# A change to a kernel

A Trainium2 kernel in raw Bass. Each change is traced through the code before it is run; then its result is given, and at the end why.

## The inputs

From the reference program:

~~~python
D_MODEL = 1024
BATCH = 1
SEQ = 512
DEPTH = 2
DEC_BATCH = 8
DEC_SEQ = 1
PAST_LEN = 4096
PAGE_SIZE = 128
A_HEADS = 8
A_NOPE = 64
A_ROPE = 32
A_V = 64
A_Q_LORA = 384
A_KV_LORA = 256
ROPE_BASE = 10000.0
ATT_BLOCK = 128
SM_SCALE = (A_NOPE + A_ROPE) ** -0.5
B_HEADS = 4
B_DK = 128
B_DV = 128
B_CHUNK = 16
C_WIDTH = D_MODEL
C_KERNEL = 3
D_FF = ((8 * D_MODEL // 3 + 127) // 128) * 128
RMS_EPS = 1e-6
N_AB_LAYERS = (DEPTH + 1) // 2
N_C_LAYERS = DEPTH // 2
AB_SPLITS = (A_Q_LORA, A_KV_LORA, A_ROPE, B_HEADS * B_DK, B_HEADS * B_DK, B_HEADS * B_DV, B_HEADS * B_DV)
AB_IN = A_Q_LORA + A_KV_LORA + A_ROPE + 2 * B_HEADS * B_DK + 2 * B_HEADS * B_DV
AB_MIX = A_HEADS * A_V + B_HEADS * B_DV
kernel_name = 'hybrid_mla_hgrn2_shortconv_macaron_step'
_drawn_inputs = setup_inputs
def setup_inputs(seed: int = 0) -> dict:
    key = jax.random.key(seed)
    ks = jax.random.split(key, 24)
    f32 = jnp.float32
    n_pages = PAST_LEN // PAGE_SIZE
    n_pool = (DEC_BATCH * n_pages * 5) // 4
    def w(k, shape, fan_in):
        return jax.random.normal(k, shape, f32) * (fan_in ** -0.5)
    def gain(k, shape):
        return 1.0 + 0.05 * jax.random.normal(k, shape, f32)
    page_table = jax.random.permutation(ks[6], n_pool)[:DEC_BATCH * n_pages].reshape(DEC_BATCH, n_pages).astype(jnp.int32)
    return {
        'x_prompt': jax.random.normal(ks[0], (BATCH, SEQ, D_MODEL), f32),
        'x_sample': jax.random.normal(ks[1], (DEC_BATCH, DEC_SEQ, D_MODEL), f32),
        'cache_ckv': jax.random.normal(ks[2], (N_AB_LAYERS, n_pool, PAGE_SIZE, A_KV_LORA), f32),
        'cache_kpe': jax.random.normal(ks[3], (N_AB_LAYERS, n_pool, PAGE_SIZE, A_ROPE), f32),
        'state_hgrn': 0.5 * jax.random.normal(ks[4], (N_AB_LAYERS, DEC_BATCH, B_HEADS, B_DK, B_DV), f32),
        'state_conv': jax.random.normal(ks[5], (N_C_LAYERS, DEC_BATCH, C_KERNEL - 1, C_WIDTH), f32),
        'page_table': page_table,
        'norm_g': gain(ks[7], (DEPTH, 3, D_MODEL)),
        'final_norm_g': gain(ks[8], (D_MODEL,)),
        'w_ffn_gate': w(ks[9], (DEPTH, 2, D_MODEL, D_FF), D_MODEL),
        'w_ffn_up': w(ks[10], (DEPTH, 2, D_MODEL, D_FF), D_MODEL),
        'w_ffn_down': w(ks[11], (DEPTH, 2, D_FF, D_MODEL), D_FF),
        'w_in_ab': w(ks[12], (N_AB_LAYERS, D_MODEL, AB_IN), D_MODEL),
        'g_q_lora': gain(ks[13], (N_AB_LAYERS, A_Q_LORA)),
        'g_kv_lora': gain(ks[14], (N_AB_LAYERS, A_KV_LORA)),
        'w_uq': w(ks[15], (N_AB_LAYERS, A_Q_LORA, A_HEADS * (A_NOPE + A_ROPE)), A_Q_LORA),
        'w_ukv': w(ks[16], (N_AB_LAYERS, A_KV_LORA, A_HEADS * (A_NOPE + A_V)), A_KV_LORA),
        'hgrn_lower_bound': 0.1 * jax.random.normal(ks[17], (DEPTH + 1, B_HEADS * B_DK), f32),
        'g_hgrn_out': gain(ks[18], (N_AB_LAYERS, B_DV)),
        'w_out_ab': w(ks[19], (N_AB_LAYERS, AB_MIX, D_MODEL), AB_MIX),
        'w_in_c': w(ks[20], (N_C_LAYERS, D_MODEL, 3 * C_WIDTH), D_MODEL),
        'w_conv_c': w(ks[21], (N_C_LAYERS, C_KERNEL, C_WIDTH), C_KERNEL),
        'w_out_c': w(ks[22], (N_C_LAYERS, C_WIDTH, D_MODEL), C_WIDTH),
    }
def setup_inputs(seed=0):
    import zlib
    import numpy as np
    out = dict(_drawn_inputs(seed))
    spreads = {}
    factors = {'cache_ckv': 2.826, 'cache_kpe': 5.191, 'g_q_lora': 8.0}
    for name, (base, spread) in spreads.items():
        noise = np.random.default_rng([zlib.crc32(name.encode()), seed]).standard_normal(out[name].shape)
        drawn = base * np.exp(spread * noise) if base else spread * noise
        out[name] = jnp.asarray(drawn.astype(out[name].dtype))
    for name, factor in factors.items():
        out[name] = (out[name] * factor).astype(out[name].dtype)
    return out
~~~

## The kernel

This version passes the check below. Parts that the changes do not touch are left out, as marked.

~~~python
from contextlib import ExitStack
import numpy as np
import concourse.bass as bass
from concourse import mybir
from concourse.alu_op_type import AluOpType as ALU
F32 = mybir.dt.float32
F32R = mybir.dt.float32r
I32 = mybir.dt.int32
ACT = mybir.ActivationFunctionType
AX = mybir.AxisListType
P = 128
D_MODEL, SEQ, BATCH_D, D_FF = 1024, 512, 8, 2816
NT = SEQ + BATCH_D
HALF = NT // 2
KC = D_MODEL // P
FC = D_FF // P
HEADS, NOPE, ROPE, VDIM, Q_LORA, KV_LORA = 8, 64, 32, 64, 384, 256
QC, CC = Q_LORA // P, KV_LORA // P
BH, DK = 4, 128
CHUNK = 16
PAGE, PAGES, POOL = 128, 32, 320
SM_SCALE = (NOPE + ROPE) ** -0.5
EPS = 1e-6
# ... lines 24 to 32 stand in the diff
AB_UNITS = 22
C_CQ, C_CKV, C_KPE, C_F, C_Q, C_I, C_G = 0, 3, 5, 6, 10, 14, 18
UQ_UNITS, UKV_UNITS = 3, 2
C_UNITS = 3 * KC
PHASES = [("first", 2 * EARLY, 2 * EARLY), ("down0a", DOWN_UNITS, KC), ("down0b", DOWN_UNITS, KC),
# ... lines 38 to 48 left out
class Call:
    def __init__(self, no, part, g0):
        self.no, self.part, self.g0 = no, part, g0
        self.pairs = range(EARLY // 2 if no == 0 else 0, SPLIT) if part == 0 else range(SPLIT, FPAIRS)
        self.end = g0 + 2 * len(self.pairs)
        self.n = U0[f"down{no}{'ab'[part]}"]
# ... lines 55 to 61 stand in the diff
for _no in range(4):
    for _part in range(2):
        CALLS.append(Call(_no, _part, CALLS[-1].end if CALLS else 0))
N_GROUPS = CALLS[-1].end
CALL_OF = {(c.no, c.part): c for c in CALLS}
def chunks_of(n):
    for no in range(4):
        for part in range(2):
# ... lines 70 to 78 left out
CH_BLK = P // CHUNK
# ... lines 80 to 85 left out
SR = (KV_LORA + ROPE) // SK
S_W = SK * P
# ... lines 88 to 100 left out
PLAIN = (1, 4)
PIECES = {0: 0, 1: 16, 2: 32, 3: 44, 4: 56, 5: 72}
SUMS_NO = {0: 0, 2: 1, 3: 2, 5: 3}
# ... lines 104 to 106 left out
G_NORM, G_FINAL, G_Q, G_KV, G_LB, G_OUT, G_CONV, G_W = 0, 48, 56, 59, 61, 73, 74, 98
def build(nc, dram):
    ctx = ExitStack()
    with ctx:
        sems = {}
        def S(name):
            if name not in sems:
                sems[name] = ctx.enter_context(nc.semaphore(name))
            return sems[name]
# ... lines 116 to 122 left out
        TOK = NT * 4
# ... lines 124 to 126 left out
        w_hi = [tile(f"w_hi{i}", [P, 8, P], F32R) for i in range(3)]
        w_lo = [tile(f"w_lo{i}", [P, 8, P], F32R) for i in range(3)]
        at_t = top[0]
# ... lines 130 to 133 left out
        gain = tile("gain", [P, G_W])
# ... lines 135 to 144 left out
        at_e = at_h + 60 * TOK
        def tiles_at(start, *specs):
            out = []
            for name, shape, *dt in specs:
                out.append(tile(name, shape, dt[0] if dt else F32, offset=start))
                end = start + int(np.prod(shape[1:])) * 4
                assert end <= nc.sbuf_usable_end, (name, end, nc.sbuf_usable_end)
                start = (end + 31) // 32 * 32
# ... lines 153 to 173 stand in the diff
        assert RING * JOB * KV_LORA * 4 <= 8 * TOK
        z_i, kd = tiles_at(R(16), ("z_i", [P, BH, NT]), ("kd", [P, BH, SEQ]))
        z_g, ke = tiles_at(R(24), ("z_g", [P, BH, NT]), ("ke", [P, BH, SEQ]))
        st4, st5, st6, st7 = tiles_at(R(28), *[(f"st{i}", [P, BH, P]) for i in range(4, BATCH_D)])
        m_hi, m_lo = tiles_at(R(16), ("m_hi", [P, KC, NT], F32R), ("m_lo", [P, KC, NT], F32R))
        z_q, = tiles_at(R(32), ("z_q", [P, BH, NT]))
        v_t, = tiles_at(R(32), ("v_t", [P, BLOCKS, HEADS * VDIM]))
# ... lines 181 to 232 left out
        ckv_s, o_sb, mx_rep, p_own0, p_own1, own_s = tiles_at(
            at_kpe + TOK, ("ckv_s", [P, CC, BATCH_D]), ("o_sb", [P, CC * P]), ("mx_rep", [P, P]), ("p_own0", [P, CG]),
            ("p_own1", [P, CG]), ("own_s", [P, BATCH_D]))
        assert (CC * BATCH_D + CC * P + P + 2 * CG + BATCH_D) * 4 <= TOK
        p_own = [p_own0, p_own1]
# ... lines 238 to 244 stand in the diff
        half = [slice(0, HALF), slice(HALF, NT)]
        def pair(g, hf):
            return bank[2 * turn(g) + hf][:, 0:HALF]
        def split_hi(n0, step=None):
            n = n0 if step is None else n0 + step
            slot = n0 % 3
            nc.scalar.wait_ge(S(f"w_loaded{slot}"), 16 * (n0 // 3 + 1) + (0 if step is None else step.loads))
            before = call_before(n0) if step is None else None
            if before:
                nc.scalar.wait_ge(S("p_done"), 7 * (before.end - 1) + SLOT_FREE[n0 - before.n])
            elif step is not None or n0 >= 3:
                nc.scalar.wait_ge(S("half_done"), 2 * n - 4)
            w = chunks_of(n0)
            nc.scalar.activation(w_hi[slot][:, 0:w, :], raw[slot][:, 0:w, :], ACT.Copy).then_inc(S("w_hi_done"), 1)
        def split_lo(n0, step=None):
            n = n0 if step is None else n0 + step
            slot = n0 % 3
# ... lines 262 to 267 stand in the diff
        S2, S1, S3, S4 = (slice(4 * k, 4 * k + 4) for k in range(4))
        def pair_source(g, i):
            return w_sum[:, SUM_PAIR[i], :] if i else w_raw[g % 2][:, 8:16, :]
        def pair_hi(call, g, i):
            if g == call.g0:
                nc.scalar.wait_ge(S("half_done"), 2 * (call.n + i) - 4)
            else:
                nc.scalar.wait_ge(S("p_done"), 7 * (g - 1) + SLOT_FREE[i])
            if i == 0:
                nc.scalar.wait_ge(S(f"w_first_loaded{g % 2}"), 16 * (g // 2 + 1))
            else:
# ... lines 279 to 293 stand in the diff
                nc.vector.wait_ge(S("w_summed"), 3 * g + 1)
                nc.vector.tensor_tensor(w_sum[:, S2, :], w_sum[:, S1, :], w[:, W11, :], ALU.add).then_inc(S("w_summed"), 1)
            else:
                nc.vector.wait_ge(S("w_summed"), 3 * g + 2)
                nc.vector.tensor_tensor(w_sum[:, S4, :], w_sum[:, S2, :], w[:, W12, :], ALU.add).then_inc(S("w_summed"), 1)
        def behind_hi(call, g, i):
            if g + 1 < call.end:
# ... lines 301 to 303 left out
        def behind_lo(call, g, i):
            if g + 1 < call.end:
                pair_lo(call, g + 1, i)
            else:
                split_lo(call.n + i)
# ... lines 309 to 323 left out
        def multiply_half(slot, g, hf, moving, chunks, first, last, wait_chunk=None):
            out = pair(g, hf)
            for t, c in enumerate(chunks):
# ... lines 327 to 329 left out
                wh, wl = w_hi[slot][:, t, :], w_lo[slot][:, t, :]
                nc.tensor.matmul(out, wh, xh, start=first and t == 0, stop=False)
                nc.tensor.matmul(out, wh, xl, start=False, stop=False)
                mm = nc.tensor.matmul(out, wl, xh, start=False, stop=last and t == len(chunks) - 1)
            mm.then_inc(S("half_done"), 1)
        def multiply(slot, g, moving, chunks, first, last, wait_chunk=None):
            for hf in range(2):
                multiply_half(slot, g, hf, moving, chunks, first, last, wait_chunk)
# ... lines 338 to 343 left out
        def norm_sum(res, hfs=(0, 1)):
# ... lines 345 to 353 left out
        def exponential(out, n):
            nc.scalar.wait_ge(S("log_taken"), n + 1)
            nc.scalar.activation(out, out, ACT.Exp, scale=-0.5).then_inc(S("factor"), 1)
        def norm_factor(res, hfs=(0, 1)):
# ... lines 358 to 366 left out
        def chunk_act(res, d, dd, split=True, hfs=(0, 1)):
            sums = split and res not in PLAIN
            for hf in hfs:
# ... lines 370 to 373 left out
                scale = gain[:, bass.ds(G_NORM + 8 * res + dd, 1)]
                if split and res in PLAIN:
                    nc.scalar.activation(h_hi[:, dd, half[hf]], src, ACT.Copy, scale=scale).then_inc(S("h_hi_done"), 1)
                    square(res, d, dd, hf)
                elif sums and dd % 2:
                    nc.scalar.activation(b2_hi[:, dd // 2, half[hf]], src, ACT.Copy, scale=scale).then_inc(S("h_hi_done"), 1)
                elif sums and hf == 0:
                    nc.scalar.activation(b11_hi[:, dd // 2, :], src, ACT.Copy, scale=scale).then_inc(S("h_hi_done"), 1)
# ... lines 382 to 388 left out
        def square(res, d, dd, hf):
            to = acc if isinstance(d, int) and d == 0 else t2
            if not res and d >= 2:
                nc.scalar.wait_ge(S("squares_added"), 2 * (d - 2) + hf + 1)
            nc.scalar.activation(to[:, half[hf]], x[:, dd, half[hf]], ACT.Square).then_inc(S("squared"), 1)
# ... lines 394 to 426 stand in the diff
            sums = split and res not in PLAIN
            scale = gain[:, bass.ds(G_NORM + 8 * res + dd, 1)]
            for hf in hfs:
                if split and res in PLAIN:
                    nc.vector.wait_ge(S("h_hi_done"), PIECES[res] + 2 * dd + hf + 1)
                    nc.vector.scalar_tensor_tensor(h_lo[:, dd, half[hf]], x[:, dd, half[hf]], scale,
                                                   h_hi[:, dd, half[hf]], op0=ALU.mult, op1=ALU.subtract) \
                        .then_inc(S("h_lo_done"), 1)
                    add_square(res, d, dd, hf)
                elif sums and (dd % 2 or hf == 0):
                    hi, lo = (t[:, dd // 2, half[hf]] for t in (b2_hi, b2_lo)) if dd % 2 else (t[:, dd // 2, :] for t in (b11_hi, b11_lo))
# ... lines 438 to 452 left out
        def add_residual(res, dd, g, n_done, scaled, hfs=(0, 1)):
# ... lines 454 to 460 left out
            for hf in hfs:
                xs = x[:, dd, half[hf]]
                nc.vector.wait_ge(S("drained"), 2 * g[1] + hf + 1)
                nc.vector.tensor_tensor(xs, xs, t1[:, half[hf]], ALU.add).then_inc(S("x_added"), 1)
# ... lines 465 to 519 left out
        def load_job(eng, kind, k, page_numbers):
# ... lines 521 to 524 left out
            to, rows, lo, width = (low, SR, low * S_W, S_W) if kind == "s" else (0, PAGE, P * S_W, KV_LORA)
# ... lines 526 to 536 left out
        def page_numbers(eng, k, jobs):
            _, values = nc.values_load_multi_w_load_instructions(
# ... lines 539 to 542 left out
        def _(sp):
            def load(n):
                w = chunks_of(n)
                if n >= 3:
                    sp.wait_ge(S("w_lo_done"), n - 2)
                sp.dma_start(raw[n % 3][:, 0:w, :].rearrange("p c m -> p (c m)"), dram["w"][n][:, 0:w * P]).then_inc(S(f"w_loaded{n % 3}"), 16)
# ... lines 549 to 560 stand in the diff
                load_groups(CALL_OF[no, 0])
                for n in range(DOWN_UNITS):
                    load(U0[f"down{no}a"] + n)
                load_groups(CALL_OF[no, 1])
                for n in range(DOWN_UNITS):
                    load(U0[f"down{no}b"] + n)
            sp.dma_start(gain[:], dram["gain"]).then_inc(S("gain_loaded"), 16)
            load(0)
            for c in range(0, KC, 2):
                sp.dma_start(x[:, c:c + 2, :], dram["x"][:, c:c + 2, :]).then_inc(S(f"x_loaded{c}"), 16)
            load(1)
            load(2)
            sp.dma_start(cst[:], dram["cst"]).then_inc(S("cst_loaded"), 16)
            sp.dma_start(pages[:], dram["pages"]).then_inc(S("pages_loaded"), 16)
# ... lines 575 to 579 left out
            sp.wait_ge(S("pages_ready"), 1)
# ... lines 581 to 585 left out
            sp.wait_ge(S("half_done"), 2 * U0["ukv"])
            for k in range(COLG, S_JOBS + LAG):
# ... lines 588 to 591 left out
                if k >= LAG and (k - LAG) % 4 == 3:
                    if k - LAG == RING - 1:
                        sp.wait_ge(S("q_lat_mm"), 1)
# ... lines 595 to 597 left out
            sp.wait_ge(S("half_done"), 2 * (U0["ab_out"] + 1))
# ... lines 599 to 603 left out
            for hf in range(2):
                for d in range(0, KC, 2):
                    sp.wait_ge(S("y_ready"), KC * hf + d + 2)
                    sp.dma_start(dram["y"][:, d:d + 2, half[hf]], x[:, d:d + 2, half[hf]]).then_inc(S("y_stored"), 16)
            sp.wait_ge(S("y_stored"), 16 * KC)
        @block.gpsimd
        def _(pool):
# ... lines 611 to 617 left out
            pool.dma_start(dram["k_pe"], k_pe[NOPE:NOPE + ROPE, :]).then_inc(S("k_pe_stored"), 16)
# ... lines 619 to 672 left out
        def _(act):
# ... lines 674 to 679 left out
            def first_pair():
                for f in range(EARLY):
# ... lines 682 to 692 left out
                    for hf in range(2):
                        act.wait_ge(S("drained"), 4 * f + 2 + hf + 1)
                        act.activation(a_hi[:, f, half[hf]], t3[:, half[hf]], ACT.Copy).then_inc(S("rounded"), 1)
                    round_sums(0, 2 * f + 1)
            def columns(no, part):
                call = CALL_OF[no, part]
                def rounded(g):
                    act.wait_ge(S("scaled"), g + 1)
                    if g % 2:
                        at = 2 * (call.pairs[(g - call.g0) // 2] % SPLIT)
                        act.activation(a_hi[:, at:at + 2, :], up[:], ACT.Copy).then_inc(S("rounded"), 1)
                    else:
                        act.activation(gate[:], gate[:], ACT.Silu).then_inc(S("rounded"), 1)
                for g in range(call.g0, call.end):
                    one, two, _ = call.banks[(g - call.g0) % 2]
                    act.wait_ge(S("p_done"), 7 * g + 1)
                    if g == call.g0:
# ... lines 710 to 724 stand in the diff
                        norm_factor(FFN_READS[no])
                rounded(call.end - 1)
            def down(no, part):
# ... lines 728 to 750 left out
            def ab_in():
# ... lines 752 to 756 left out
                for u in range(AB_UNITS):
# ... lines 758 to 762 left out
                    if u in (6, 8):
                        k = (u - 6) // 2
                        to, width = ((acc, Q_LORA), (t3, KV_LORA))[k]
# ... lines 766 to 770 left out
                    if u == 8:
                        for c in range(QC):
                            act.wait_ge(S("cq_scaled"), c + 1)
                            act.activation(cq_hi[:, c, :], z_mla[:, c, :], ACT.Copy).then_inc(S("cq_hi_done"), 1)
# ... lines 775 to 777 left out
                    if u == 10:
                        act.wait_ge(S("ckv_ready"), CC)
                        act.activation(ckv_hi[:], ckv, ACT.Copy).then_inc(S("ckv_hi_done"), 1)
# ... lines 781 to 1003 left out
        def _(dve):
# ... lines 1005 to 1014 left out
            def first_pair():
                factor_ready(0)
                for f in range(EARLY):
# ... lines 1018 to 1033 left out
                    for hf in range(2):
                        dve.wait_ge(S("rounded"), 4 * f + 2 + hf + 1)
                        dve.tensor_tensor(a_lo[:, f, half[hf]], t3[:, half[hf]], a_hi[:, f, half[hf]], ALU.subtract).then_inc(S("a_lo_done"), 1)
                    sums_rest(0, 2 * f + 1)
# ... lines 1038 to 1044 stand in the diff
                    else:
                        if g == call.g0 and part == 0:
                            factor_ready(FFN_READS[no])
                        dve.tensor_tensor(gate[:], gate[:], r[:].unsqueeze(1).to_broadcast([P, 2, NT]), ALU.mult).then_inc(S("scaled"), 1)
                def rest(g):
# ... lines 1050 to 1090 stand in the diff
                name = f"down{no}{'ab'[part]}"
                n0, g0, res = U0[name], G0[name], FFN_READS[no] + 1
                last = no == 3 and part == 1
                for d in range(KC - last):
# ... lines 1095 to 1097 left out
                    add_residual(res, d, (g0 + d, g0 + d), both_halves(n0 + 2 * d + 1), scaled=True)
# ... lines 1099 to 1108 left out
            def last_column():
                d, n, g = KC - 1, U0["down3b"] + 2 * (KC - 1), G0["down3b"] + KC - 1
                done = 2 * n + 2, 2 * n + 4
                def scaled(hf, chunks):
                    dve.wait_ge(S("factor"), factors_before(6) + hf + 1)
                    dve.wait_ge(S("x_added"), X_ADDED[6] + 2 * KC - 1 + hf)
                    for c in chunks:
                        dve.scalar_tensor_tensor(x[:, c, half[hf]], x[:, c, half[hf]], gain[:, G_FINAL + c:G_FINAL + c + 1], r[:, half[hf]],
                                                 op0=ALU.mult, op1=ALU.mult).then_inc(S("y_ready"), 1)
# ... lines 1118 to 1133 left out
            def ab_in():
# ... lines 1135 to 1142 left out
                def gates(u):
# ... lines 1144 to 1148 left out
                    if u == 9:
                        dve.wait_ge(S("cq_scaled"), QC)
                        dve.wait_ge(S("cq_hi_done"), QC)
                        dve.tensor_tensor(cq_lo[:], z_mla[:, 0:QC, :], cq_hi[:], ALU.subtract).then_inc(S("cq_lo_done"), QC)
# ... lines 1153 to 1204 left out
                def own_rows():
                    own = slice(SEQ, NT)
# ... lines 1207 to 1333 left out
            def hgrn():
# ... lines 1335 to 1357 left out
                for m in range(HG):
                    h, b = divmod(m, BLOCKS)
                    dve.wait_ge(S("state_mm"), m + 1)
                    for c in range(CH_BLK):
                        e = CH_BLK * m + c
                        kv = bank[2 + c // 4][:, (c % 4) * P:(c % 4 + 1) * P]
                        to = s_ring[:, (e + 1) % (2 * CH_BLK), :]
# ... lines 1365 to 1406 left out
                for n, units_of in enumerate(STATE_SETS):
                    dve.wait_ge(S("kv_mm"), n + 1)
                    for i, (h, late) in enumerate(units_of):
                        if h == 0:
                            dve.wait_ge(S(f"st_loaded{late}"), 16 * HALF_B)
                        for b in range(late * HALF_B, (late + 1) * HALF_B):
                            at = (b - late * HALF_B) * P
                            last = dve.scalar_tensor_tensor(st[b][:, h, :], st[b][:, h, :], f_s[:, h, b:b + 1], bank[i][:, at:at + P],
# ... lines 1415 to 1538 left out
            for k in range(3):
                dve.tensor_tensor(lb[:, k, :], logit[k], lb[:, 3, :], ALU.subtract).then_inc(S("lb_step"), 1)
            split_lo(0)
            for i, (d, hf) in enumerate(first_pieces):
                dve.wait_ge(S(f"x_loaded{d // 2 * 2}"), 16)
                dve.wait_ge(S("h_hi_done"), i + 1)
                hi, lo = first_chunk(d, hf)
                dve.scalar_tensor_tensor(lo, x[:, d, half[hf]], gain[:, G_NORM + d:G_NORM + d + 1],
                                         hi, op0=ALU.mult, op1=ALU.subtract).then_inc(S("h_lo_done"), 1)
# ... lines 1548 to 1555 left out
            dve.tensor_tensor(lb[:, 3, :], lb[:, 0, :], lb[:, 1, :], ALU.add).then_inc(S("lb_step"), 1)
            dve.wait_ge(S("lb_step"), 6)
            dve.tensor_tensor(lb[:, 3, :], lb[:, 3, :], lb[:, 2, :], ALU.add).then_inc(S("lb_step"), 1)
# ... lines 1559 to 1563 left out
            dve.tensor_scalar(lb[:, 3, :], lb[:, 2, :], -1.0, 1.0, ALU.mult, ALU.add).then_inc(S("lb_step"), 1)
# ... lines 1565 to 1580 left out
        def _(pe):
            mm = nc.tensor.matmul
# ... lines 1583 to 1596 left out
            def columns(no, part):
                call, res = CALL_OF[no, part], FFN_READS[no]
                def piece_made(k, i):
# ... lines 1600 to 1612 stand in the diff
                    last.then_inc(S("p_done"), 1)
                def b11(i):
                    return b11_hi[:, i, :], b11_lo[:, i, :]
                def b21(i):
                    return b2_hi[:, i, half[0]], b2_lo[:, i, half[0]]
                def b22(i):
                    return b2_hi[:, i, half[1]], b2_lo[:, i, half[1]]
                def summed(k):
# ... lines 1621 to 1648 stand in the diff
                name = f"down{no}{'ab'[part]}"
                call, n0, g0 = CALL_OF[no, part], U0[name], G0[name]
# ... lines 1651 to 1657 stand in the diff
                for d in range(KC - (no == 3 and part == 1)):
                    group_free(g0 + d)
                    for u in range(DOWN_U):
                        unit_ready(n0 + 2 * d + u)
                        if d == 0:
                            pe.wait_ge(S("a_lo_done"), 2 * EARLY + call.end // 2 - (2 if part and u == 0 else 1))
                        multiply((n0 + 2 * d + u) % 3, g0 + d, a_chunk, DOWN_IN[part][u * width:(u + 1) * width],
                                 u == 0, u == DOWN_U - 1, (first_unit, last_pair)[u] if d == 0 else None)
            def ffn(no):
                for part in range(2):
                    columns(no, part)
                    down(no, part)
            def last_column():
                n, g = U0["down3b"] + 2 * (KC - 1), G0["down3b"] + KC - 1
                width = len(DOWN_IN[1]) // DOWN_U
# ... lines 1673 to 1726 left out
            def queries():
                n0, g0 = U0["uq"], G0["uq"]
                pe.wait_ge(S("cq_lo_done"), QC)
                for h in range(HEADS):
# ... lines 1731 to 1734 left out
                    for hf in range(2):
                        out = pair(g0 + h, hf)
                        for c in range(QC):
                            u, t = divmod(QC * h + c, 8)
                            wh, wl = w_hi[(n0 + u) % 3][:, t, :], w_lo[(n0 + u) % 3][:, t, :]
# ... lines 1740 to 1937 left out
            def keys():
# ... lines 1939 to 1943 left out
                for j in range(HEADS // 2):
                    for c in range(CC):
                        out, xh, xl = bank[j][:], ckv_hi[:, c, 0:SEQ], ckv_lo[:, c, 0:SEQ]
                        wh, wl = (w[c][k][:, j, :] for k in range(2))
# ... lines 1948 to 1953 left out
                for t in range(BLOCKS):
                    tok = slice(t * P, (t + 1) * P)
                    pe.wait_ge(S("k_kept"), 3 * (t + 1))
                    for c in range(CC):
                        out, xh, xl = bank[t][:], ckv_hi[:, c, tok], ckv_lo[:, c, tok]
                        wh, wl = (w[c][k][:, HEADS // 2:HEADS, :] for k in range(2))
                        mm(out, xh, wh, start=c == 0, stop=False)
                        one = mm(out, xl, wh, start=False, stop=False)
# ... lines 1962 to 2045 left out
        part = np.zeros((KC, DOWN_U, P, 8, P), w.dtype)
# ... lines 2047 to 2060 left out
def lay_out(i):
# ... lines 2062 to 2072 left out
    gate, up, _ = ffns[0]
# ... lines 2074 to 2080 left out
    gain = np.zeros((P, G_W), np.float32)
# ... lines 2082 to 2141 left out
~~~

## The check

Each version is built for the chip and then run in the instruction-level simulator with its race detector on. The run must end, and the outputs must be finite and agree with the reference within bounds. A version can fail by a data race, a semaphore race, a deadlock, NaN or inf, wrong values, a read of memory that it has not written, or a refusal by the build. The simulator fills memory that was never written with NaN and refuses most reads of bytes that still belong to an earlier tile. The race detector takes semaphore waits and drains, with what follows from them, as order. Queue order serves between TensorE's matmuls and transposes, except in the row-tile case below; on another engine it does not order a compute instruction's write after an earlier compute instruction's read, whatever the distance. It also counts as data races, when nothing orders them, two engines on one PSUM bank and 32-partition quadrant, reads included; two matmuls from different row tiles of one tiling mode into one bank and quadrant; and two Pool instructions in which different Q7 cores both read or both write the same 16 partitions, the cores being counted from each operand's start partition. A wait on an engine's compute instruction covers its earlier compute instructions. Most reads of SBUF or PSUM bytes last written under another tensor's name are refused, padding included.

## Change 1, to the kernel above

~~~diff
--- before.py
+++ after.py
@@ -24,9 +24,9 @@
 NEG = -1e30
 UNIT = 8 * P
 FPAIRS = FC // 2
-SPLIT = 7
+SPLIT = 6
 A_SLOTS = 2 * SPLIT
-DOWN_IN = ([*range(12)], [12, 13, *range(8)])
+DOWN_IN = ([*range(12)], [*range(10)])
 DOWN_U = 2
 DOWN_UNITS = KC * DOWN_U
 EARLY = 4
@@ -55,7 +55,7 @@
         self.groups = G0[f"down{no}{'ab'[part]}"]
         last, ahead = turn(self.groups - 1), turn(self.groups)
         other = 3 - last - ahead
-        self.banks = ((2 * other, 2 * ahead, 2 * other + 1), (2 * last, 2 * ahead + 1, 2 * last + 1))
+        self.banks = ((2 * other, 2 * other + 1, 2 * ahead), (2 * last, 2 * last + 1, 2 * ahead + 1))
     def slot(self, i):
         return (self.n + i) % 3
 CALLS = []
@@ -153,21 +153,22 @@
             return out
         def R(n):
             return at_h + n * TOK
-        sum_hi, sum_lo, b11_hi, b11_lo = tiles_at(R(0), ("sum_hi", [P, KC // 2, 3, HALF], F32R), ("sum_lo", [P, KC // 2, 3, HALF], F32R),
-                                                  ("b11_hi", [P, KC // 2, HALF], F32R), ("b11_lo", [P, KC // 2, HALF], F32R))
-        b2_hi, b2_lo, sum4 = tiles_at(R(44), ("b2_hi", [P, KC // 2, NT], F32R), ("b2_lo", [P, KC // 2, NT], F32R),
-                                      ("sum4", [P, KC // 2, HALF]))
-        a_hi, = tiles_at(R(16), ("a_hi", [P, A_SLOTS, NT], F32R))
-        a_lo, = tiles_at(R(30), ("a_lo", [P, A_SLOTS, NT], F32R))
-        b12_hi, b12_lo = tiles_at(R(24), ("b12_hi", [P, KC // 2, HALF], F32R), ("b12_lo", [P, KC // 2, HALF], F32R))
-        xg, sums = tiles_at(R(38), ("xg", [P, 2, HALF]), ("sums", [P, 3, HALF]))
+        sum_hi, sum_lo = tiles_at(R(0), ("sum_hi", [P, KC // 2, 4, HALF], F32R), ("sum_lo", [P, KC // 2, 4, HALF], F32R))
+        a_hi, a_lo = tiles_at(R(16), ("a_hi", [P, A_SLOTS, NT], F32R), ("a_lo", [P, A_SLOTS, NT], F32R))
+        b12_hi, b12_lo, xg_first, = tiles_at(R(32), ("b12_hi", [P, KC // 2, HALF], F32R), ("b12_lo", [P, KC // 2, HALF], F32R),
+                                             ("xg_first", [P, 2, HALF]))
+        sums, = tiles_at(R(38), ("sums", [P, 4, HALF]))
+        w4_hi, w4_lo = tiles_at(R(40), ("w4_hi", [P, 4, P], F32R), ("w4_lo", [P, 4, P], F32R))
+        b11_lo, b2_hi, b2_lo, b11_hi = tiles_at(R(42), ("b11_lo", [P, KC // 2, HALF], F32R), ("b2_hi", [P, KC // 2, NT], F32R),
+                                                ("b2_lo", [P, KC // 2, NT], F32R), ("b11_hi", [P, KC // 2, HALF], F32R))
         w_sum, = tiles_at(R(54), ("w_sum", [P, 16, P]))
-        w_raw0, w_raw1, p6 = tiles_at(R(58), ("w_raw0", [P, 16, P]), ("w_raw1", [P, 16, P]), ("p6", [P, HALF]))
+        w_raw0, w_raw1 = tiles_at(R(58), ("w_raw0", [P, 16, P]), ("w_raw1", [P, 16, P]))
         w_raw = [w_raw0, w_raw1]
         gate, = tiles_at(at_kpe, ("gate", [P, 2, NT]))
-        up, = tiles_at(at_t + TOK, ("up", [P, 2, NT]))
-        kept, = tiles_at(at_t, ("kept", [P, 2, HALF]))
-        p1, p15 = kept[:, 0, :], kept[:, 1, :]
+        kept, = tiles_at(at_t, ("kept", [P, 3, HALF]))
+        up, = tiles_at(at_t + 3 * TOK // 2, ("up", [P, 2, NT]))
+        xg, = tiles_at(at_t + 2 * TOK, ("xg", [P, 2, HALF]))
+        p6, p1, p15 = (kept[:, k, :] for k in range(3))
         q_t, = tiles_at(R(0), ("q_t", [P, HEADS, NT]))
         v_raw = tiles_at(R(8), *[(f"v_raw{i}", [P, JOB, KV_LORA]) for i in range(RING)])
         w_uk, = tiles_at(R(8) + 4 * JOB * KV_LORA * 4, ("w_uk", [NOPE, HEADS, KV_LORA]))
@@ -238,7 +239,8 @@
         s_all, p_t = tiles_at(at_t, ("s_all", [P, S_COLS]), ("p_t", [P, S_COLS]))
         assert 2 * S_COLS * 4 <= 4 * TOK
         v_ext, c_tail, c_last = tiles_at(R(36), ("v_ext", [P, 2 + NT]), ("c_tail", [P, KC, 2]), ("c_last", [P, KC, BATCH_D]))
-        bank = [ctx.enter_context(nc.psum_tensor(f"bank{i}", [P, 512], F32)) for i in range(8)]
+        banks = ctx.enter_context(nc.psum_tensor("banks", [P, 8, 512], F32))
+        bank = [banks[:, i, :] for i in range(8)]
         ident = cst[:, C_IDENT:C_IDENT + P]
         ones = cst[:, C_ONES:C_ONES + P]
         sel = cst[:, C_SEL:C_SEL + P]
@@ -262,6 +264,8 @@
             w = chunks_of(n0)
             nc.vector.wait_ge(S("w_hi_done"), n + 1)
             nc.vector.tensor_tensor(w_lo[slot][:, 0:w, :], raw[slot][:, 0:w, :], w_hi[slot][:, 0:w, :], ALU.subtract).then_inc(S("w_lo_done"), 1)
+        def between_banks(i, j):
+            return banks[:, i:j + 1:j - i, 0:HALF] if i < j else banks[:, i:(j - 1 if j else None):j - i, 0:HALF]
         SLOT_FREE = (2, 4, 6)
         SUM_PAIR = (None, slice(0, 8), slice(8, 16))
         W21, W22, W11, W12 = (slice(4 * k, 4 * k + 4) for k in range(4))
@@ -279,15 +283,23 @@
                 nc.scalar.wait_ge(S("w_summed"), 3 * g + i + 1)
             nc.scalar.activation(w_hi[call.slot(i)][:], pair_source(g, i), ACT.Copy).then_inc(S("pair_hi_done"), 1)
         def pair_lo(call, g, i):
-            nc.vector.wait_ge(S("pair_hi_done"), 3 * g + i + 1)
+            nc.vector.wait_ge(S("pair_hi_done"), 4 * g + i + 1)
             nc.vector.tensor_tensor(w_lo[call.slot(i)][:], pair_source(g, i), w_hi[call.slot(i)][:], ALU.subtract).then_inc(S("pair_lo_done"), 1)
+        def w4_high(g):
+            nc.scalar.wait_ge(S(f"w_second_loaded{g % 2}"), 16 * (g // 2 + 1))
+            if g:
+                nc.scalar.wait_ge(S("p_done"), 7 * g)
+            nc.scalar.activation(w4_hi[:], w_raw[g % 2][:, W22, :], ACT.Copy).then_inc(S("pair_hi_done"), 1)
+        def w4_low(g):
+            nc.vector.wait_ge(S("pair_hi_done"), 4 * g + 4)
+            nc.vector.tensor_tensor(w4_lo[:], w_raw[g % 2][:, W22, :], w4_hi[:], ALU.subtract).then_inc(S("pair_lo_done"), 1)
         def weight_sums(g, part):
             w = w_raw[g % 2]
             if part == 0:
                 nc.vector.wait_ge(S(f"w_first_loaded{g % 2}"), 16 * (g // 2 + 1))
                 nc.vector.wait_ge(S(f"w_second_loaded{g % 2}"), 16 * (g // 2 + 1))
                 if g:
-                    nc.vector.wait_ge(S("pair_lo_done"), 3 * g)
+                    nc.vector.wait_ge(S("pair_lo_done"), 4 * g - 1)
                 nc.vector.tensor_tensor(w_sum[:, 4:12, :].rearrange("p (k c) m -> p k c m", k=2),
                                         w[:, W21, :].unsqueeze(1).to_broadcast([P, 2, 4, P]),
                                         w[:, 4:12, :].rearrange("p (k c) m -> p k c m", k=2), ALU.add).then_inc(S("w_summed"), 1)
@@ -394,33 +406,36 @@
         def scale_half(res, dd):
             n = 4 * SUMS_NO[res] + dd // 2
             if n:
-                nc.scalar.wait_ge(S("sums_made"), 6 * (n - 1) + 4)
-            nc.scalar.activation(xg[:, dd % 2, :], x[:, dd, half[1]], ACT.Copy, scale=gain[:, G_NORM + 8 * res + dd:G_NORM + 8 * res + dd + 1]) \
+                nc.scalar.wait_ge(S("sums_made"), 7 * (n - 1) + 4)
+            nc.scalar.activation((xg if res else xg_first)[:, dd % 2, :], x[:, dd, half[1]], ACT.Copy, scale=gain[:, G_NORM + 8 * res + dd:G_NORM + 8 * res + dd + 1]) \
                 .then_inc(S("x_scaled"), 1)
         def round_sums(res, dd):
-            n, i, which = 4 * SUMS_NO[res] + dd // 2, dd // 2, SUMS_OF[dd % 2]
-            nc.scalar.wait_ge(S("sums_made"), 6 * n + (4 if dd % 2 else 1))
-            nc.scalar.activation(sum_hi[:, i, which, :], sums[:, which, :], ACT.Copy).then_inc(S("x_scaled"), 1)
-        SUMS_OF = (slice(0, 1), slice(1, 3))
+            n, i = 4 * SUMS_NO[res] + dd // 2, dd // 2
+            for which in SUMS_OF[dd % 2]:
+                nc.scalar.wait_ge(S("sums_made"), 7 * n + (1, None, 4, 5)[which.stop - 1])
+                nc.scalar.activation(sum_hi[:, i, which, :], sums[:, which, :], ACT.Copy).then_inc(S("x_scaled"), 1)
+        SUMS_OF = ((slice(0, 1),), (slice(1, 3), slice(3, 4)))
         def token_sums(res, dd):
-            n, i = 4 * SUMS_NO[res] + dd // 2, dd // 2
+            n = 4 * SUMS_NO[res] + dd // 2
             own = x[:, dd, half[0]]
             scale = gain[:, G_NORM + 8 * res + dd:G_NORM + 8 * res + dd + 1]
-            nc.vector.wait_ge(S("x_scaled"), 4 * n + 1 + 2 * (dd % 2))
+            scaled = xg if res else xg_first
+            nc.vector.wait_ge(S("x_scaled"), 5 * n + 1 + 2 * (dd % 2))
             if dd % 2 == 0:
                 if n:
-                    nc.vector.wait_ge(S("sums_made"), 6 * n)
-                nc.vector.scalar_tensor_tensor(sums[:, 0, :], own, scale, xg[:, 0, :], op0=ALU.mult, op1=ALU.subtract).then_inc(S("sums_made"), 1)
+                    nc.vector.wait_ge(S("sums_made"), 7 * n)
+                nc.vector.scalar_tensor_tensor(sums[:, 0, :], own, scale, scaled[:, 0, :], op0=ALU.mult, op1=ALU.subtract).then_inc(S("sums_made"), 1)
                 return
-            nc.vector.wait_ge(S("sums_made"), 6 * n + 2)
-            nc.vector.tensor_tensor(sums[:, 1, :], sums[:, 0, :], xg[:, 1, :], ALU.add).then_inc(S("sums_made"), 1)
-            nc.vector.tensor_tensor(sums[:, 2, :], xg[:, 0, :], xg[:, 1, :], ALU.subtract).then_inc(S("sums_made"), 1)
-            nc.vector.wait_ge(S("sums_made"), 6 * n + 3)
-            nc.vector.scalar_tensor_tensor(sum4[:, i, :], own, scale, sums[:, 1, :], op0=ALU.mult, op1=ALU.subtract).then_inc(S("sums_made"), 1)
+            nc.vector.wait_ge(S("sums_made"), 7 * n + 2)
+            nc.vector.tensor_tensor(sums[:, 1, :], sums[:, 0, :], scaled[:, 1, :], ALU.add).then_inc(S("sums_made"), 1)
+            nc.vector.tensor_tensor(sums[:, 2, :], scaled[:, 0, :], scaled[:, 1, :], ALU.subtract).then_inc(S("sums_made"), 1)
+            nc.vector.wait_ge(S("sums_made"), 7 * n + 3)
+            nc.vector.scalar_tensor_tensor(sums[:, 3, :], own, scale, sums[:, 1, :], op0=ALU.mult, op1=ALU.subtract).then_inc(S("sums_made"), 1)
         def sums_rest(res, dd):
-            n, i, which = 4 * SUMS_NO[res] + dd // 2, dd // 2, SUMS_OF[dd % 2]
-            nc.vector.wait_ge(S("x_scaled"), 4 * n + 2 + 2 * (dd % 2))
-            nc.vector.tensor_tensor(sum_lo[:, i, which, :], sums[:, which, :], sum_hi[:, i, which, :], ALU.subtract).then_inc(S("sums_made"), 1)
+            n, i = 4 * SUMS_NO[res] + dd // 2, dd // 2
+            for which in SUMS_OF[dd % 2]:
+                nc.vector.wait_ge(S("x_scaled"), 5 * n + (2, None, 4, 5)[which.stop - 1])
+                nc.vector.tensor_tensor(sum_lo[:, i, which, :], sums[:, which, :], sum_hi[:, i, which, :], ALU.subtract).then_inc(S("sums_made"), 1)
         def b_count(res, dd, hf):
             return PIECES[res] + 3 * (dd // 2) + dd % 2 + hf + 1
         def chunk_dve(res, d, dd, split=True, hfs=(0, 1)):
@@ -549,12 +564,12 @@
             def load_groups(call):
                 for g in range(call.g0, call.end):
                     if g >= 2:
-                        sp.wait_ge(S("pair_lo_done"), 3 * (g - 2) + 1)
+                        sp.wait_ge(S("pair_lo_done"), 4 * (g - 2) + 1)
                         sp.wait_ge(S("w_summed"), 3 * (g - 2) + 3)
                     sp.dma_start(w_raw[g % 2][:, 8:16, :].rearrange("p c m -> p (c m)"), dram["w_group"][g][:, UNIT:2 * UNIT]) \
                         .then_inc(S(f"w_first_loaded{g % 2}"), 16)
                     if g >= 2:
-                        sp.wait_ge(S("p_done"), 7 * (g - 1))
+                        sp.wait_ge(S("pair_lo_done"), 4 * (g - 2) + 4)
                     sp.dma_start(w_raw[g % 2][:, 0:8, :].rearrange("p c m -> p (c m)"), dram["w_group"][g][:, 0:UNIT]) \
                         .then_inc(S(f"w_second_loaded{g % 2}"), 16)
             def load_down(no):
@@ -710,15 +725,16 @@
                         if no or part:
                             act.wait_ge(S("x_added"), X_BEFORE[no, part])
                     if g:
-                        act.wait_ge(S("combined"), 4 * g)
+                        act.wait_ge(S("combined"), 2 * g)
                     act.activation(p1, bank[one][:, 0:HALF], ACT.Copy).then_inc(S("p_kept"), 1)
+                    w4_high(g)
                     if g > call.g0:
                         rounded(g - 1)
                     behind_hi(call, g, 0)
                     act.wait_ge(S("p_done"), 7 * g + 3)
-                    act.activation(p6[:], bank[two][:, 0:HALF], ACT.Copy).then_inc(S("p_kept"), 1)
+                    act.activation(p6, bank[two][:, 0:HALF], ACT.Copy).then_inc(S("p_kept"), 1)
                     act.wait_ge(S("p_done"), 7 * g + 4)
-                    act.activation(p15, bank[one][:, 0:HALF], ACT.Copy).then_inc(S("p_kept"), 1)
+                    act.activation(p15, bank[one][:, 0:HALF], ACT.Copy, scale=-1.0).then_inc(S("p_kept"), 1)
                     behind_hi(call, g, 1)
                     behind_hi(call, g, 2)
                     if g == call.g0 and part == 0 and no:
@@ -1038,7 +1054,7 @@
             def columns(no, part):
                 call = CALL_OF[no, part]
                 def scaled(g):
-                    dve.wait_ge(S("combined"), 4 * g + 4)
+                    dve.wait_ge(S("combined"), 2 * g + 2)
                     if g % 2:
                         dve.wait_ge(S("rounded"), 4 * EARLY + g)
                         dve.tensor_tensor(up[:], up[:], gate[:], ALU.mult).then_inc(S("scaled"), 1)
@@ -1050,41 +1066,40 @@
                     dve.wait_ge(S("rounded"), 4 * EARLY + g + 1)
                     at = 2 * (call.pairs[(g - call.g0) // 2] % SPLIT)
                     dve.tensor_tensor(a_lo[:, at:at + 2, :], up[:], a_hi[:, at:at + 2, :], ALU.subtract).then_inc(S("a_lo_done"), 1)
-                def last_quarter(g):
-                    to = (gate, up)[g % 2]
-                    dve.wait_ge(S("p_done"), 7 * g + 7)
-                    dve.tensor_tensor(to[:, 1, half[0]], bank[call.banks[(g - call.g0) % 2][1]][:, 0:HALF], p1, ALU.subtract).then_inc(S("combined"), 1)
-                    scaled(g)
-                for g in range(call.g0, call.end):
-                    one, two, three = (bank[b][:, 0:HALF] for b in call.banks[(g - call.g0) % 2])
-                    to = (gate, up)[g % 2]
-                    if g > call.g0:
-                        last_quarter(g - 1)
-                        behind_lo(call, g - 1, 2)
-                    elif no == 1 and part == 0:
-                        dve.wait_ge(S("k_pe_stored"), 16)
+                def outer_quarters(g):
+                    one, two, three = call.banks[(g - call.g0) % 2]
+                    to = (gate, up)[g % 2][:].rearrange("p a (h t) -> p (a h) t", h=2)
                     if g:
                         dve.wait_ge(S("scaled"), g)
                     if g % 2:
                         dve.wait_ge(S("a_lo_done"), 2 * EARLY + g // 2)
-                    dve.wait_ge(S("p_done"), 7 * g + 2)
-                    dve.wait_ge(S("p_kept"), 3 * g + 1)
-                    dve.tensor_tensor(to[:, 0, half[0]], three, p1, ALU.add).then_inc(S("combined"), 1)
+                    dve.wait_ge(S("p_done"), 7 * g + 5)
+                    dve.wait_ge(S("p_kept"), 3 * g + 3)
+                    dve.tensor_tensor(to[:, 0:4:3, :], between_banks(three, two), kept[:, 1:3, :], ALU.add).then_inc(S("combined"), 1)
+                def inner_quarters(g):
+                    one, two, _ = call.banks[(g - call.g0) % 2]
+                    to = (gate, up)[g % 2][:].rearrange("p a (h t) -> p (a h) t", h=2)
+                    dve.wait_ge(S("p_done"), 7 * g + 7)
+                    dve.tensor_tensor(to[:, 1:3, :], between_banks(one, two), kept[:, 0:2, :], ALU.subtract).then_inc(S("combined"), 1)
+                    scaled(g)
+                for g in range(call.g0, call.end):
+                    if g > call.g0:
+                        inner_quarters(g - 1)
+                        behind_lo(call, g - 1, 2)
+                    elif no == 1 and part == 0:
+                        dve.wait_ge(S("k_pe_stored"), 16)
+                    w4_low(g)
                     if g > call.g0 and g % 2 == 0:
                         rest(g - 1)
-                    behind_lo(call, g, 0)
                     if g + 1 < call.end:
                         weight_sums(g + 1, 0)
-                    dve.wait_ge(S("p_done"), 7 * g + 5)
-                    dve.wait_ge(S("p_kept"), 3 * g + 3)
-                    dve.tensor_tensor(to[:, 1, half[1]], two, p15, ALU.subtract).then_inc(S("combined"), 1)
+                    behind_lo(call, g, 0)
+                    outer_quarters(g)
                     if g + 1 < call.end:
                         weight_sums(g + 1, 1)
-                    dve.wait_ge(S("p_done"), 7 * g + 6)
-                    dve.tensor_tensor(to[:, 0, half[1]], one, p6[:], ALU.subtract).then_inc(S("combined"), 1)
                     behind_lo(call, g, 1)
                 g = call.end - 1
-                last_quarter(g)
+                inner_quarters(g)
                 behind_lo(call, g, 2)
                 rest(g)
             def down(no, part):
@@ -1600,13 +1615,13 @@
                     if no and k < 3:
                         pe.wait_ge(S("h_lo_done"), PIECES[res] + 3 * i + k + 1)
                     else:
-                        pe.wait_ge(S("sums_made"), 6 * (4 * SUMS_NO[res] + i + 1))
-                def product(g, to, slot, t0, moving, start, needs):
+                        pe.wait_ge(S("sums_made"), 7 * (4 * SUMS_NO[res] + i) + (6 if needs == 3 else 7))
+                def product(g, to, hi, lo, t0, moving, start, needs):
                     for i in range(KC // 2):
-                        if g == call.g0 and part == 0 and (no or needs == 3):
+                        if g == call.g0 and part == 0 and (no or needs >= 3):
                             piece_made(needs, i)
                         xh, xl = moving(i)
-                        wh, wl = w_hi[slot][:, t0 + i, :], w_lo[slot][:, t0 + i, :]
+                        wh, wl = hi[:, t0 + i, :], lo[:, t0 + i, :]
                         mm(to, wh, xh, start=start and i == 0, stop=False, skip_group_check=not start)
                         mm(to, wh, xl, start=False, stop=False, skip_group_check=not start)
                         last = mm(to, wl, xh, start=False, stop=i == KC // 2 - 1, skip_group_check=not start)
@@ -1621,28 +1636,28 @@
                     return lambda i: (sum_hi[:, i, k, :], sum_lo[:, i, k, :])
                 for g in range(call.g0, call.end):
                     one, two, three = (bank[b][:, 0:HALF] for b in call.banks[(g - call.g0) % 2])
+                    slot0, slot1, slot2 = (call.slot(i) for i in range(3))
                     if g >= 2:
-                        pe.wait_ge(S("combined"), 4 * (g - 1))
+                        pe.wait_ge(S("combined"), 2 * (g - 1))
                     if g < call.g0 + 2:
                         pe.wait_ge(S("drained"), 2 * (call.groups - 1 + g - call.g0))
-                    pe.wait_ge(S("pair_lo_done"), 3 * g + 1)
-                    product(g, one, call.slot(0), 0, b11, True, 0)
-                    product(g, three, call.slot(0), 4, b21, True, 1)
-                    pe.wait_ge(S("pair_lo_done"), 3 * g + 2)
-                    product(g, two, call.slot(1), 0, summed(1), True, 3)
+                    pe.wait_ge(S("pair_lo_done"), 4 * g + 1)
+                    product(g, one, w_hi[slot0], w_lo[slot0], 0, b11, True, 0)
+                    product(g, three, w_hi[slot0], w_lo[slot0], 4, b21, True, 1)
+                    pe.wait_ge(S("pair_lo_done"), 4 * g + 2)
+                    product(g, two, w_hi[slot1], w_lo[slot1], 0, summed(1), True, 3)
                     if g == call.g0 and part == 0 and no:
                         norm_sum(res)
                     pe.wait_ge(S("p_kept"), 3 * g + 1)
-                    product(g, one, call.slot(1), 4, summed(0), False, 3)
-                    pe.wait_ge(S("pair_lo_done"), 3 * g + 3)
+                    product(g, one, w_hi[slot1], w_lo[slot1], 4, summed(0), False, 3)
+                    pe.wait_ge(S("pair_lo_done"), 4 * g + 3)
                     pe.wait_ge(S("p_kept"), 3 * g + 2)
-                    product(g, two, call.slot(2), 0, summed(2), False, 3)
+                    product(g, two, w_hi[slot2], w_lo[slot2], 0, summed(2), False, 3)
                     pe.wait_ge(S("p_kept"), 3 * g + 3)
-                    product(g, one, call.slot(2), 4, b22, False, 2)
-                    pe.wait_ge(S("combined"), 4 * g + 2)
-                    for i in range(KC // 2):
-                        last = mm(two, w_raw[g % 2][:, 4 + i, :], sum4[:, i, :], start=False, stop=i == KC // 2 - 1, skip_group_check=True)
-                    last.then_inc(S("p_done"), 1)
+                    product(g, one, w_hi[slot2], w_lo[slot2], 4, b22, False, 2)
+                    pe.wait_ge(S("pair_lo_done"), 4 * g + 4)
+                    pe.wait_ge(S("combined"), 2 * g + 1)
+                    product(g, two, w4_hi, w4_lo, 0, summed(3), False, 4)
             def a_chunk(c, hf):
                 return a_hi[:, c, half[hf]], a_lo[:, c, half[hf]]
             def down(no, part):
@@ -1651,7 +1666,7 @@
                 width = len(DOWN_IN[part]) // DOWN_U
                 def first_unit(c, hf):
                     if c == DOWN_IN[part][0]:
-                        pe.wait_ge(S("combined"), 4 * (call.end - 1 + hf))
+                        pe.wait_ge(S("combined"), 2 * (call.end - 1 + hf))
                 def last_pair(c, hf):
                     if part and c == DOWN_IN[part][-2]:
                         pe.wait_ge(S("a_lo_done"), 2 * EARLY + call.end // 2)
~~~

### Trace

1. The diff, hunk by hunk.
- `SPLIT` 7 to 6, so `A_SLOTS` is 12; `DOWN_IN` part 1 becomes ten chunks.
- `call.banks` permuted.
- Tiles re-placed: `sum_hi`/`sum_lo` gain a fourth sum, `sum4` goes, `w4_hi`/`w4_lo`, `xg_first` and a three-row `kept` appear, `up` and `xg` move.
- PSUM becomes one tensor `banks`; `between_banks` views two banks.
- `pair_hi_done`/`pair_lo_done` now step 4 per group, with `w4_high`/`w4_low` added.
- `sums_made` steps 7 and `x_scaled` 5 per chunk pair.
- SP reload waits change.
- ACT negates `p15`.
- DVE combines two quarters at a time; `combined` steps 2 per group.
- PE `product` takes operand tiles; the seventh product is hi/lo split.
- `first_unit` follows the new `combined` count.

2. Which work belongs to which call? `FPAIRS` is 11. Call (0,0) takes pairs 2..5, with four groups-of-two: g 0..7, `end` 8. Call (0,1) takes pairs 6..10, g 8..17. Slots are `2 * (pair % 6)`: part 0 fills chunks up to 11 and part 1 fills 0..9. `DOWN_IN` matches: 12 + 10 = 22. The host layout lines are left out, so its mapping stays unread.

3. Space. TOK is 520*4 = 2080 B. `sum_hi` is 4*4*260*4 = 16640 = 8 TOK, so the sums fill R(0)..R(16). `a_hi` is R(16)..R(28), `a_lo` R(28)..R(40). `b12_*` and `xg_first` span R(32)..R(37), under `a_lo` slots 4..8; EARLY uses slots 0..3, ending at R(32). `sums` at R(38) lies on `a_lo` slots 10 and 11. `w4_*` take 4096 B from R(40), below R(42). The b tiles run R(42)..R(54). The tail shrinks by `p6`. `kept` is 1.5 TOK and `up` starts there, spanning to 3.5 TOK; `xg` sits inside `up`. The owners of `top` are left out, so that overlap is not decided.

4. Can `between_banks` give illegal views? Ascending (1,4) gives 1:5:3, banks 1 and 4. Descending (5,2) gives 5:1:-3, banks 5 and 2; (3,0) gives 3:None:-3, banks 3 and 0. Partitions stay in dim 0. Each DVE instruction has one PSUM tensor and one SBUF tensor, within the Trainium skill's PSUM page limit of one PSUM input for VectorE.

5. Do the quarters come out right? Over (a, h), indices 0:4:3 are quarters 0 and 3: `three + p1` and `two + (-p15)`. Indices 1:3 are `one - p6` and `two - p1`. These equal the old four formulas, provided quarter 3 reads `two` after product 5 and before product 7, and the inner quarters read `one` after product 6 and `two` after product 7. `inner_quarters` waits `7 * g + 7`, and `outer_quarters` waits `7 * g + 5`. Product 6 then writes `one` while DVE reads `three` and `two`, which are other banks. Product 7 writes `two` after `combined` 2g+1. No collision there.

6. Counts for the split. ACT order for g=0: pair 0,1,2 (1..3), `w4_high(0)` (4), pair 0 of g=1 (5). `pair_lo` for g=1, i=0 waits 4+0+1 = 5. DVE does `w4_low(0)` before `behind_lo(call, 0, 0)`, the same order. `weight_sums(1, 0)` waits 3, the three pairs of g=0, since W22 comes from `w_raw`. Middle trip g=5: `w4_low` waits 24, and ACT issues it after `p_done` 35, which ends the old reads of `w4`. SP reloads the second half for g=2 after `pair_lo_done` 4, when `w4_low(0)` has read it and ACT's read lies behind it.

7. Counts for the token sums. In one pair: sum 0 is 1, its low part 2, sums 1, 2 and 3 are 3, 4, 5, low parts 6 and 7. `round_sums` waits 4 for rows 1:3 and 5 for row 3. PE waits 6 for needs 3 and 7 for needs 4. These agree.

8. Does `combined` close a cycle? PE at g waits 2(g-1), produced by `inner_quarters(g-2)`. ACT before `p1` of g waits 2g, produced by `inner_quarters(g-1)`, which needs `p_done` 7g, needing no later ACT copy. No cycle appears.

9. Now the down product after part 0: who makes its last input chunks visible to PE? The untouched line is `pe.wait_ge(S("a_lo_done"), 2 * EARLY + call.end // 2 - (2 if part and u == 0 else 1))`. For call (0,0), with `first_pair` giving 8 increments and `rest` one per pair, it waits 8 + 4 - 1 = 11. Pairs 2, 3, 4 give 9, 10, 11, so chunks up to 9 are covered. Pair 5, chunks 10 and 11, is the twelfth. Before the change the last part-0 pair was 6, chunks 12 and 13, which `range(12)` did not read; `-1` fitted that. Now unit u=1 at d=0 reads chunks 6..11.

10. Does `last_pair` supply it? It says `if part and c == DOWN_IN[part][-2]`. With part 0 it is false, and the change leaves it so. For part 1, u=0 reads chunks 0..4 with pairs 6..8 done, and u=1 gets the full count at c=8, which is right. Only part 0 is short.

11. Could another wait cover it? DVE's end of call is `inner_quarters(g)`, `behind_lo(call, g, 2)`, `rest(g)`. `first_unit` waits `combined` 14 and 16, the latter incremented in `inner_quarters(7)`, before `rest(7)`. Units n0 and n0+1 are split by `behind_lo` i=0 and i=1, also before `rest(7)`. The `drained` condition of `group_free` concerns earlier groups; the bodies of `group_free` and `unit_ready` are left out, but nothing in their use names the last pair. The write `a_lo[:, 10:12, :]` in `rest(7)` follows all these increments. The `a_hi[:, 10:12, :]` write by ACT in `rounded(call.end - 1)` is likewise behind `scaled` 8, later than `combined` 16. At d=1 the next unit's split comes after `rest`, so the gap is d=0, u=1, both halves.

12. Forecast. PE at down0a reads `a_hi` and `a_lo` chunks 10 and 11 with no semaphore after their writers; the order is missing on every schedule and recurs in every part-0 down. If timing puts the read first, the bytes are also stale or unwritten (`sums` shares R(38)), which could surface as a memory read refusal, but the unordered pair is the certain fault. No build fault or deadlock was found. A data race is forecast.

Verdict before the run: it fails with a data race (chance of passing: 5 in 100).

### Result

The version was refused by the build.

~~~text
AssertionError: SBUF tensor sb_up_93 offset=73136 not aligned to 32
  line 2146, in kernel: build(nc, dram)
  line 169, in build: up, = tiles_at(at_t + 3 * TOK // 2, ("up", [P, 2, NT]))
  line 149, in tiles_at: out.append(tile(name, shape, dt[0] if dt else F32, offset=start))
  line 122, in tile: return nc.alloc_sbuf_tensor_at(f"sb_{name}", shape, dt, offset=offset)
~~~

## Trying a fix

The build refuses tile `up` because its offset 73136 is not a multiple of 32. The message's line 169 is the changed `up, = tiles_at(at_t + 3 * TOK // 2, ...)`. TOK is 520 * 4 = 2080, so the added offset is 3120, or 97 * 32 + 16, and `at_t` is 70016, a multiple of 32. `tiles_at` rounds only between tiles of one call. A repair must start `up` at an aligned byte behind `kept`; one call for both gives 3136 and keeps the layout. The stop hid two faults, mended too. `piece_made(k, i)` tests `needs`, a parameter of `product` only; its own `k` carries that number. Step 9's missing order needs `last_pair` to wait in part 0, whose twelve chunks include the last pair.

~~~diff
--- before.py
+++ after.py
@@ -166,6 +166,5 @@
         w_raw = [w_raw0, w_raw1]
         gate, = tiles_at(at_kpe, ("gate", [P, 2, NT]))
-        kept, = tiles_at(at_t, ("kept", [P, 3, HALF]))
-        up, = tiles_at(at_t + 3 * TOK // 2, ("up", [P, 2, NT]))
+        kept, up = tiles_at(at_t, ("kept", [P, 3, HALF]), ("up", [P, 2, NT]))
         xg, = tiles_at(at_t + 2 * TOK, ("xg", [P, 2, HALF]))
         p6, p1, p15 = (kept[:, k, :] for k in range(3))
@@ -1616,5 +1615,5 @@
                         pe.wait_ge(S("h_lo_done"), PIECES[res] + 3 * i + k + 1)
                     else:
-                        pe.wait_ge(S("sums_made"), 7 * (4 * SUMS_NO[res] + i) + (6 if needs == 3 else 7))
+                        pe.wait_ge(S("sums_made"), 7 * (4 * SUMS_NO[res] + i) + (6 if k == 3 else 7))
                 def product(g, to, hi, lo, t0, moving, start, needs):
                     for i in range(KC // 2):
@@ -1669,5 +1668,5 @@
                         pe.wait_ge(S("combined"), 2 * (call.end - 1 + hf))
                 def last_pair(c, hf):
-                    if part and c == DOWN_IN[part][-2]:
+                    if c == DOWN_IN[part][-2]:
                         pe.wait_ge(S("a_lo_done"), 2 * EARLY + call.end // 2)
                 for d in range(KC - (no == 3 and part == 1)):
~~~

`up` now spans bytes 3136 to 7296 from `at_t`, aligned and inside the 4 * TOK = 8320 that `s_all` and `p_t` use. `piece_made` waits 6 for kind 3 and 7 for kind 4, as the sums are counted. In down0a, chunk 10 waits for `a_lo_done` 12, reached by `rest(7)` without help from that down product. Risks left are the owners of `top` and the host layout for `DOWN_IN`. A pass is more likely than not. Chance of passing: 75 in 100.

The patched version passed the check.

The run confirms that the three edits together pass; no run tested any of them alone, and the patched version was not run on a chip. The patch cures the placement fault and gives up nothing of the change. The wait added in part 0 is order that the reads of chunks 10 and 11 need. The left-out owners of `top` and host layout, named as risks, brought no failure in the check.

## Why change 1 failed

The deciding rule is the builder's: a tensor placed by hand as in this kernel must start on a 32-byte boundary. It comes from the message, and `start = (end + 31) // 32 * 32` in `tiles_at` hints at it. Before the change the line placed `up` at `at_t + TOK`, a whole row, which keeps an aligned base aligned.

The second fault rests on Python's scope rule: a nested function sees its own parameters and those of the functions around it, not those of a sibling such as `product`. The third rests on the semaphore rule: a reader on another engine must be ordered, by a wait or by what follows from waits, after the last write of the bytes that it reads. The old `range(12)` needed no wait for the last pair of part 0, because it did not read chunks 12 and 13.

On a chip. The build refuses this version, so no program exists and nothing reaches a chip.

The trace in hindsight. Step 3 went wrong. It wrote "`kept` is 1.5 TOK and `up` starts there" and checked only extents. It did not take the start modulo 32, though `tiles_at` prints the rounding by 32 and this is the only new start at half a `TOK`.

Step 7 was also false. It said that PE waits "6 for needs 3 and 7 for needs 4", but `piece_made` cannot see `needs`. The first call of it, in the third product of group 0, would have stopped the build with a NameError.

Step 11's remark that "at d=1 the next unit's split comes after `rest`" is false of unit `n0 + 2`, the first unit of d=1. `behind_lo(call, g, 2)` splits it before `rest(g)`. That unit reads chunks 0 to 5 only, so it does not touch the last pair.

The race that steps 9 and 10 find holds by the printed waits: 11 of 12 increments while unit 1 reads chunks 10 and 11. The build stopped before the race detector could report it. In the patched version `last_pair` waits for all 12, and the check passes. Step 12 forecast that race, but a build fault came first, although it said that none was found.

To carry over. When a change places a tile by hand, above all at a fraction of a row size, take the offset modulo the builder's 32-byte alignment, since `tiles_at` leaves the first start unrounded. When a condition is edited inside a nested helper, check that each name in it is visible there: in the helper itself, in a function around it or in the module.
